# A change to a kernel

A Trainium2 kernel in raw Bass. Each change is traced through the code before it is run; then its result is given, and at the end why.

## The inputs

From the reference program:

~~~python
D_MODEL = 1024
BATCH = 1
SEQ = 512
DEPTH = 2
CTX_LEN = 256
GRID_W = 64
Q_BLOCK = 128
RET_CHUNK = 128
ROPE_BASE = 10000.0
NORM_EPS = 1e-6
N_MOD = 6
RET_HEADS = 4
RET_DK = 128
RET_DV = 256
RET_DECAY_START = 5.0
RET_BWD_OFFSET = 0.5
MLA_HEADS = 8
MLA_Q_RANK = 256
MLA_KV_RANK = 256
MLA_NOPE = 64
MLA_ROPE = 32
MLA_V = 128
GQA_HEADS = 8
GQA_KV_HEADS = 2
GQA_HD = 128
FFN_HIDDEN = ((8 * D_MODEL + 3 * 256 - 1) // (3 * 256)) * 256
RET_W = RET_HEADS * RET_DV
MLA_W = MLA_HEADS * MLA_V
GQA_W = GQA_HEADS * GQA_HD
N_BRANCH = 3
IN_SIZES = (
    RET_HEADS * RET_DK,
    RET_HEADS * RET_DK,
    RET_W,
    RET_W,
    MLA_Q_RANK,
    MLA_KV_RANK,
    MLA_ROPE,
    GQA_W,
    GQA_KV_HEADS * GQA_HD,
    GQA_KV_HEADS * GQA_HD,
    N_BRANCH * D_MODEL,
)
IN_DIM = sum(IN_SIZES)
kernel_name = 'hybrid_ret_mla_gqa_dit_trunk'
_drawn_inputs = setup_inputs
def setup_inputs(seed: int = 0) -> dict:
    key = jax.random.key(seed)
    ks = jax.random.split(key, 22)
    f32 = jnp.float32
    D = D_MODEL
    def normal(k, shape, s=1.0):
        return jax.random.normal(k, shape, f32) * s
    def dense(k, shape, fan_in, gain=1.0):
        return jax.random.normal(k, shape, f32) * (gain * fan_in ** -0.5)
    def norm_gain(k, shape):
        return 1.0 + 0.02 * jax.random.normal(k, shape, f32)
    return {
        'x': normal(ks[0], (BATCH, SEQ, D)),
        'c': normal(ks[1], (BATCH, D)),
        'ctx': normal(ks[2], (BATCH, CTX_LEN, D)),
        'c_ctx': normal(ks[3], (D,)),
        'w_mod': dense(ks[4], (DEPTH, D, N_MOD * D), D, 0.5),
        'b_mod': normal(ks[5], (DEPTH, N_MOD * D), 0.02),
        'g_mix': norm_gain(ks[6], (DEPTH, D)),
        'w_in': dense(ks[7], (DEPTH, D, IN_DIM), D),
        'g_mla_q': norm_gain(ks[8], (DEPTH, MLA_Q_RANK)),
        'g_mla_kv': norm_gain(ks[9], (DEPTH, MLA_KV_RANK)),
        'w_mla_qb': dense(ks[10], (DEPTH, MLA_Q_RANK, MLA_HEADS * (MLA_NOPE + MLA_ROPE)), MLA_Q_RANK),
        'w_mla_kvb': dense(ks[11], (DEPTH, MLA_KV_RANK, MLA_HEADS * (MLA_NOPE + MLA_V)), MLA_KV_RANK),
        'g_gqa_q': norm_gain(ks[12], (DEPTH, GQA_HD)),
        'g_gqa_k': norm_gain(ks[13], (DEPTH, GQA_HD)),
        'w_ret_o': dense(ks[14], (DEPTH, RET_W, D), RET_W),
        'w_mla_o': dense(ks[15], (DEPTH, MLA_W, D), MLA_W),
        'w_gqa_o': dense(ks[16], (DEPTH, GQA_W, D), GQA_W),
        'w_out': dense(ks[17], (DEPTH, D, D), D),
        'g_ffn': norm_gain(ks[18], (DEPTH, D)),
        'w_ffn_in': dense(ks[19], (DEPTH, D, 2 * FFN_HIDDEN), D),
        'w_ffn_out': dense(ks[20], (DEPTH, FFN_HIDDEN, D), FFN_HIDDEN),
        'g_final': norm_gain(ks[21], (D,)),
    }
def setup_inputs(seed=0):
    import zlib
    import numpy as np
    out = dict(_drawn_inputs(seed))
    spreads = {}
    factors = {'g_mix': 8.0,
     'g_mla_q': 8.0,
     'g_mla_kv': 8.0,
     'w_mla_qb': 2.944,
     'g_gqa_q': 8.0,
     'g_gqa_k': 8.0,
     'g_ffn': 6.684,
     'g_final': 2.743}
    for name, (base, spread) in spreads.items():
        noise = np.random.default_rng([zlib.crc32(name.encode()), seed]).standard_normal(out[name].shape)
        drawn = base * np.exp(spread * noise) if base else spread * noise
        out[name] = jnp.asarray(drawn.astype(out[name].dtype))
    for name, factor in factors.items():
        out[name] = (out[name] * factor).astype(out[name].dtype)
    return out
~~~

## The kernel

This version passes the check below. Parts that the changes do not touch are left out, as marked.

~~~python
from contextlib import ExitStack
import numpy as np
import concourse.bass as bass
from concourse import mybir
F32 = mybir.dt.float32
F32R = mybir.dt.float32r
ALU = mybir.AluOpType
ACT = mybir.ActivationFunctionType
AX = mybir.AxisListType
P = 128
D = 1024
LAT = 512
CTX = 256
TOK = LAT + CTX
DEPTH = 2
KT = D // P
# ... lines 17 to 20 left out
MLA_HEADS, MLA_RANK, MLA_NOPE, MLA_ROPE, MLA_V = 8, 256, 64, 32, 128
MLA_QK = MLA_NOPE + MLA_ROPE
RKT = MLA_RANK // P
GQA_HEADS, GQA_KV, GQA_HD = 8, 2, 128
FFN = 2816
# ... lines 26 to 31 stand in the diff
O_RV = O_RK + RET_HEADS * RET_DK
O_RG = O_RV + RET_HEADS * RET_DV
# ... lines 34 to 46 left out
def add(a, b, times=1):
    out = dict(a)
    for name, n in b.items():
# ... lines 50 to 56 stand in the diff
LAG = {"s_rinv": 1, "s_pn": 1, "t_ready": 2, "t_hi": 2, "t_lo": 2, "y_ready": 2, "y_hi": 2, "y_lo": 2}
def attention(nq, first=0, last=0):
# ... lines 59 to 62 left out
def total(*parts):
    out = {}
    for part in parts:
        out = add(out, part)
    return out
def plan():
    phases, now = [], {"f_lo": 2, "y_lo": 1, "m_add": 1}
    def phase(kind, layer, turns, per, once=(), **args):
        nonlocal now
        once = dict(once)
        phases.append(dict(kind=kind, layer=layer, turns=turns, per=per, base=dict(now), once=once, **args))
        now = add(add(now, once), per, turns)
    for layer in range(DEPTH):
        full = layer < DEPTH - 1
        nt = TOK if full else LAT
        nq = nt // P
# ... lines 79 to 85 stand in the diff
            {"chunk": 6, "free0": 3, "free1": 2, "v_stat": 2, "v_std": 2, "v_rstd": 2,
             "v_norm": 4, "v_hi": 5, "v_lo": 5, "tab": 1}, ROPED))
        head = total({"chunk": 2, "free0": 3, "k_ready": 1}, PLAIN, PLAIN, ROPED)
        att = attention(nq)
        phase("mla_first", layer, 0, {}, total(head, head, attention(nq, first=1)), nt=nt)
# ... lines 91 to 97 stand in the diff
        query = total({"chunk": 1, "free0": 1}, NORMED, ROPED)
        phase("gqa_first", layer, 0, {}, total(query, query, attention(nq, first=1)), nt=nt)
# ... lines 100 to 102 left out
        phase("ret", layer, RET_HEADS, total(
            {"chunk": 6, "free0": 4, "free1": 4, "dec": 1, "rs_ready": units, "rs_sd": units,
             "rs_hi": units, "rs_lo": units, "rs_used": units, "v_stat": 1, "v_std": 1, "v_rstd": 1,
# ... lines 106 to 112 stand in the diff
        phase("norm", layer, 0, {}, norm, nt=nt, first=False)
        for g, (t0, n) in enumerate(GROUPS):
# ... lines 115 to 121 stand in the diff
    return phases, now
PHASES, TOTALS = plan()
NCHUNK = TOTALS["chunk"]
class At:
    def __init__(self, ph, i=0, end=False):
        self.base, self.per, self.i = ph["base"], ph["per"], i
        if end:
            self.base, self.i = add(add(ph["base"], ph["once"]), ph["per"], ph["turns"]), 0
    def v(self, name, k=0):
        per = self.per.get(name, 0)
        at = self.base.get(name, 0) + k
        return at + self.i * per if per else at
    def slot(self, k):
        return (self.base.get("chunk", 0) + k) % 2
    def half(self, k):
        return (self.base.get("chunk", 0) + k) // 2 + 1 + self.i * (self.per.get("chunk", 0) // 2)
class Tiles:
    def __init__(self, at, ka, nq, first):
        self.at, self.ka, self.nq, self.first = at, ka, nq, first
    def v(self, name, m):
        n = self.nq // 2 if name[0] == "y" else self.nq
        return self.at.v(name, self.ka * n + m + 1 + (0 if self.first else LAG.get(name, 0)))
# ... lines 144 to 153 left out
def build(nc, a):
    ctx = ExitStack()
    with ctx:
        def sb(name, shape, dt=F32):
            return ctx.enter_context(nc.sbuf_tensor(name, shape, dt))
        sems = {}
        def sem(name):
            if name not in sems:
                sems[name] = ctx.enter_context(nc.semaphore(name))
            return sems[name]
        at = (nc.sbuf_base + 31) // 32 * 32
# ... lines 165 to 170 stand in the diff
        wh, wl = sb("wh", [P, 2, CH], F32R), sb("wl", [P, 2, CH], F32R)
        kh, kl = sb("kh", [P, TOK], F32R), sb("kl", [P, TOK], F32R)
# ... lines 173 to 175 left out
        tmp = sb("tmp", [P, 3, TOK])
# ... lines 177 to 179 left out
        at = (nc.sbuf_base + 31) // 32 * 32
        fence = sb("fence", [P, DEC + 8])
# ... lines 182 to 196 stand in the diff
        mark = sb("mark", [P, 4])
        rs, ri = sb("rs", [P, 6]), sb("ri", [P, 6])
        qsc = sb("qsc", [P, 2, 6])
        ps = ctx.enter_context(nc.psum_tensor("ps", [P, 8 * LAT], F32))
        BANK = LAT
        def home(kind, i, k=0):
# ... lines 203 to 210 left out
        AUX = 2
        TURN = 0
        TRANS = 2 * BANK
# ... lines 214 to 221 stand in the diff
        ptl_f = ptl[:, :, :].rearrange("p a b -> p (a b)")
        xspill = nc.dram_tensor("xspill", (D, TOK), F32, kind="Internal").ap()
# ... lines 224 to 229 stand in the diff
                for s in range(2):
                    sp.wait_ge(sem("w_lo"), 2 * i + (s - 1))
                    src = a["stream"][bass.ds(2 * i + s, 1)].rearrange("a p n -> (a p) n")
                    sp.dma_start(raw[:, s, :], src).then_inc(sem(f"raw_in{s}"), 16)
            sp.wait_ge(sem("out_done"), 16 * KT)
        @block.scalar
        def _(act):
            def split(at, k):
                s = at.slot(k)
                act.wait_ge(sem(f"raw_in{s}"), at.half(k) * 16)
                used = at.v("chunk", k - 1)
                if not isinstance(used, int) or used > 0:
                    act.wait_ge(sem("product"), used)
                act.activation(wh[:, s, :], raw[:, s, :], ACT.Copy).then_inc(sem("w_hi"), 1)
            def plain(at, kc, slot, dst, rows=P, nt=TOK):
                act.wait_ge(sem("product"), at.v("chunk", kc + 1))
# ... lines 246 to 251 left out
                act.wait_ge(sem("product"), at.v("chunk", kc + 1))
# ... lines 253 to 297 left out
                        act.wait_ge(sem("product"), at.v("chunk", 2 * kp + 1))
                        act.wait_ge(sem("v_lo"), at.v("v_lo", kp))
                        act.activation(tmp[0:MLA_QK, 0, 0:nt], pair(0)[0:MLA_QK, 0:nt], ACT.Copy).then_inc(
                            sem("free0"), 1)
# ... lines 302 to 312 left out
            def gqa_query(at, kq, par, nt, layer):
                col = layer * G_LAYER + 2 * KT + 2 * RKT
                def fill(n):
                    if n == 0:
                        split(at, kq + 1)
                    if n == 1:
                        act.wait_ge(sem("product"), at.v("chunk", kq + 1))
                        act.wait_ge(sem("v_lo"), at.v("v_lo", kq))
                        act.activation(tmp[:, 0, 0:nt], pair(0)[:, 0:nt], ACT.Copy, scale=gains[:, col:col + 1])
                        act.activation(tmp[:, 2, 0:nt], pair(0)[:, 0:nt], ACT.Square).then_inc(sem("free0"), 1)
                    if n == 3:
# ... lines 324 to 326 left out
                        act.wait_ge(sem("v_full"), at.v("v_full", kq + 1))
# ... lines 328 to 350 stand in the diff
            for ph in PHASES:
# ... lines 352 to 367 stand in the diff
                        if ph["first"]:
# ... lines 369 to 373 left out
                        act.activation(tmp[:, t % 2, 0:nt], xz[:, t, 0:nt], ACT.Square).then_inc(sem("sq"), 1)
# ... lines 375 to 378 left out
                    act.wait_ge(sem("mod"), at.v("mod"))
# ... lines 380 to 393 left out
                            act.wait_ge(sem("product"), at.v("chunk", 2 * j + k + 1))
# ... lines 395 to 425 left out
                elif kind == "gqa_in":
                    act.wait_ge(sem("free1"), at.v("free1"))
                    act.dma_start(rope[:, :, :], a["rope"][0]).then_inc(sem("tab_in"), 16)
                    for j in range(GQA_KV):
                        split(at, 2 * j + 1)
                        act.wait_ge(sem("product"), at.v("chunk", 2 * j + 1))
                        act.wait_ge(sem("v_lo"), at.v("v_lo", j))
                        act.activation(tmp[:, 0, :], pair(0)[:, :], ACT.Copy)
                        act.activation(tmp[:, 1, :], pair(0)[:, :], ACT.Square).then_inc(sem("free0"), 1)
                        split(at, 2 * j + 2)
                        act.wait_ge(sem("product"), at.v("chunk", 2 * j + 2))
                        act.activation(prob[:, 0, :], pair(1)[:, :], ACT.Copy).then_inc(sem("free1"), 1)
                        std(at, j, TOK, GQA_HD)
                        act.wait_ge(sem("vt"), at.v("vt", j + 1))
                        act.activation(vh[:, j, :], pair(1)[:, :], ACT.Copy).then_inc(sem("vt_hi"), 1)
                        act.wait_ge(sem("v_full"), at.v("v_full", j + 1))
                        act.activation(keys[j][0][:, :], tmp[:, 0, :], ACT.Copy).then_inc(sem("v_hi"), 1)
                elif kind == "merge":
                    act.wait_ge(sem("v_lo"), at.v("v_lo"))
                    act.wait_ge(sem("y_lo"), at.v("y_lo"))
# ... lines 446 to 461 stand in the diff
                        t = At(ph, i)
                        act.dma_start(dec[:, :], a["dec"][bass.ds(i, 1)].rearrange("a p n -> (a p) n")).then_inc(
                            sem("dec_in"), 16)
                        act.wait_ge(sem("v_lo"), t.v("v_lo"))
                        for e in range(2):
                            split(t, e + 1)
                            act.wait_ge(sem("product"), t.v("chunk", e + 1))
                            act.activation(prob[:, e, :], pair(e)[:, :], ACT.Copy).then_inc(sem(f"free{e}"), 1)
                        split(t, 3)
                        act.wait_ge(sem("product"), t.v("chunk", 3))
                        act.activation(tmp[:, 0, 0:nt], pair(0)[:, 0:nt], ACT.Copy).then_inc(sem("free0"), 1)
# ... lines 473 to 479 left out
                            act.wait_ge(sem("product"), t.v("chunk", 5 + e))
# ... lines 481 to 506 left out
                elif kind == "z":
                    act.wait_ge(sem("mg_add"), at.v("mg_add"))
                    for t in range(KT):
                        act.activation(yh[:, t, 0:nt], xz[:, t, 0:nt], ACT.Copy).then_inc(sem("z_hi"), 1)
                    act.wait_ge(sem("z_lo"), at.v("z_lo", KT))
                    load_x(xspill if layer else a["xT"])
                    x_loads += 1
                elif kind == "out":
                    if at.v("chunk") + 2 * turns < NCHUNK:
# ... lines 516 to 526 stand in the diff
                                split(At(ph, i), k + 1)
                        split(At(ph, turns - 1), 1)
# ... lines 529 to 533 left out
                            act.wait_ge(sem("product"), t.v("chunk", 2 * k + 1))
                            act.wait_ge(sem("free1"), t.v("free1", k - 1))
                            act.activation(tmp[:, k, 0:nt], pair(0)[:, 0:nt], ACT.Silu).then_inc(sem("free0"), 1)
                            split(t, 2 * k + 2)
                            act.wait_ge(sem("free1"), t.v("free1", k + 1))
# ... lines 539 to 541 left out
                    act.wait_ge(sem("free0"), at.v("free0"))
                    act.wait_ge(sem("free1"), at.v("free1"))
# ... lines 544 to 546 left out
                        act.activation(tmp[:, t % 2, 0:nt], xz[:, t, 0:nt], ACT.Square).then_inc(sem("sq"), 1)
# ... lines 548 to 555 left out
        def _(dve):
            def split(at, k):
                s = at.slot(k)
                dve.wait_ge(sem("w_hi"), at.v("chunk", k + 1))
                dve.tensor_tensor(wl[:, s, :], raw[:, s, :], wh[:, s, :].bitcast(F32), ALU.subtract).then_inc(
                    sem("w_lo"), 1)
# ... lines 562 to 644 left out
                        dve.wait_ge(sem("free0"), at.v("free0", 3 * kp + 1))
# ... lines 646 to 660 left out
                        dve.wait_ge(sem("free0"), at.v("free0", kq + 1))
# ... lines 662 to 673 left out
            def heads(ph):
                if ph["kind"].startswith("mla"):
                    return (lambda at, kp, par: mla_head(at, kp, par, ph["nt"])), lambda par: lambda n: MLA_QK ** -0.5
                return ((lambda at, kq, par: gqa_query(at, kq, par, ph["nt"])),
# ... lines 678 to 692 stand in the diff
            for ph in PHASES:
                kind, layer, at = ph["kind"], ph["layer"], At(ph)
# ... lines 695 to 706 stand in the diff
                        dve.scalar_tensor_tensor(
                            out=gm[:, j, :, :], in0=mods[:, layer, (3 * j + 1) * KT:(3 * j + 2) * KT, :], scalar=1.0,
                            in1=gains[:, g0 + j * KT:g0 + (j + 1) * KT].unsqueeze(2).to_broadcast([P, KT, 2]),
                            op0=ALU.add, op1=ALU.mult).then_inc(sem("mod"), 1)
                        dve.wait_ge(sem("mod"), at.v("mod", n + 1))
# ... lines 712 to 772 left out
                elif kind == "gqa_in":
                    tabs += 1
                    dve.wait_ge(sem("tab_in"), 16 * tabs)
                    for j in range(GQA_KV):
# ... lines 777 to 784 left out
                        dve.tensor_tensor(vl[:, j, :], pair(1)[:, :], vh[:, j, :].bitcast(F32),
                                          ALU.subtract).then_inc(sem("vt_lo"), 1)
                        dve.wait_ge(sem("v_norm"), at.v("v_norm", j + 1))
                        roped(at, (j, j), j, 0, j + 1, *keys[j], P, 0, TOK)
                elif kind == "merge":
# ... lines 790 to 800 stand in the diff
                                              ALU.mult).then_inc(sem("free1"), 1)
                            if not ph["first"]:
                                dve.wait_ge(sem("free1"), t.v("free1", k + 1))
                                dve.tensor_tensor(z, z, prob[:, k:k + 1, 0:nt], ALU.add).then_inc(sem("mg_add"), 1)
                                dve.wait_ge(sem("mg_add"), t.v("mg_add", k + 1))
# ... lines 806 to 847 left out
                elif kind == "z":
                    for t in range(KT):
                        dve.wait_ge(sem("z_hi"), at.v("z_hi", t + 1))
                        dve.tensor_tensor(yl[:, t, 0:nt], xz[:, t, 0:nt], yh[:, t, 0:nt].bitcast(F32),
                                          ALU.subtract).then_inc(sem("z_lo"), 1)
                    x_loads += 1
                elif kind == "out":
                    dve.wait_ge(sem("m_add"), at.v("m_add"))
                    if ph["mod"] == 2:
                        dve.wait_ge(sem("x_in"), 16 * KT * x_loads)
                    for k in range(2):
# ... lines 859 to 870 stand in the diff
                                ins = dve.scalar_tensor_tensor(
# ... lines 872 to 879 stand in the diff
                            turn(i)
# ... lines 881 to 890 left out
                            dve.wait_ge(sem("free0"), t.v("free0", k + 1))
                            dve.wait_ge(sem("product"), t.v("chunk", 2 * k + 2))
                            dve.wait_ge(sem("f_lo"), t.v("f_lo", k - 1))
                            dve.tensor_tensor(prob[:, k, 0:nt], pair(1)[:, 0:nt], tmp[:, k, 0:nt],
                                              ALU.mult).then_inc(sem("free1"), 1)
# ... lines 896 to 918 left out
                pool.memset(mark[:, k:k + 1], 0.0).then_inc(sem("f_lo"), 1)
            pool.memset(mark[:, 2:3], 0.0).then_inc(sem("y_lo"), 1)
            pool.memset(mark[:, 3:4], 0.0).then_inc(sem("m_add"), 1)
# ... lines 922 to 955 left out
                                sem("f_lo"), 1)
        @block.tensor
        def _(pe):
            def three(outs, lhs, rhs, start, stop):
                for n, (w, x) in enumerate(((0, 0), (0, 1), (1, 0))):
                    for out, cols in outs:
                        ins = pe.matmul(out, lhs[w], rhs[x](cols), start=start and n == 0, stop=stop and n == 2)
                return ins
            def project(at, kc, slot, kfree, mov, kts, nt, cut, rows=P, kt0=0, ktn=None, done=True, piece=False, late={}):
                s = at.slot(kc)
                if kfree is not None and (at.base.get(f"free{slot}", 0) + kfree > 0 or not isinstance(at.i, int)):
                    pe.wait_ge(sem(f"free{slot}"), at.v(f"free{slot}", kfree))
# ... lines 968 to 975 stand in the diff
                if done:
                    ins.then_inc(sem("product"), 1)
                return ins
            H = [lambda k, c, x=x: x[:, k, c[0]:c[1]] for x in (hh, hl)]
            Y = [lambda k, c, x=x: x[:, k, c[0]:c[1]] for x in (yh, yl)]
            R = [[lambda k, c, j=j, x=x: ranks[:, j, x, k, c[0]:c[1]] for x in range(2)] for j in range(2)]
            whole = lambda kt: slice(kt * P, (kt + 1) * P)
# ... lines 983 to 1020 left out
            def values(c, m, vpar):
# ... lines 1022 to 1024 left out
                for s in range(st):
                    ins = three([(ps[:, OUTS:OUTS + 2 * P], None)],
# ... lines 1027 to 1045 stand in the diff
                    s = at.slot(c0 + 1)
                    if n == 0:
                        project(at, c0, 0, 3 * kp, R[0], RKT, nt,
                                lambda kt: slice(kt * P, kt * P + MLA_QK), rows=MLA_QK)
                    if n == 1:
                        pe.wait_ge(sem("free0"), at.v("free0", 3 * kp + 1))
# ... lines 1052 to 1054 left out
                        pe.wait_ge(sem("w_lo"), at.v("chunk", c0 + 2))
# ... lines 1056 to 1061 left out
                        pe.wait_ge(sem("free0"), at.v("free0", 3 * kp + 2))
# ... lines 1063 to 1068 left out
                        ins.then_inc(sem("product"), 1)
                return fill
            def gqa_query(at, kq, nt):
                def fill(n):
# ... lines 1073 to 1075 left out
                    if n == 2:
                        pe.wait_ge(sem("free0"), at.v("free0", kq + 1))
                        for j in range(nt // P):
                            ins = pe.matmul(ps[:, QSUM + j:QSUM + j + 1], tmp[:, 2, j * P:(j + 1) * P],
                                            ones[:, 0:1], start=True, stop=True)
                        ins.then_inc(sem("v_stat"), 1)
# ... lines 1082 to 1084 left out
                return fill
            def heads(ph):
# ... lines 1087 to 1103 stand in the diff
                        for r0, r1 in ranges(nt):
                            ins = pe.matmul(pair(AUX)[:, r0:r1], ones[:, :], tmp[:, t % 2, r0:r1], start=t == 0,
                                            stop=t == KT - 1)
                        ins.then_inc(sem("sq_used"), 1)
# ... lines 1108 to 1119 left out
                    pe.wait_ge(sem("free0"), at.v("free0", 3))
# ... lines 1121 to 1138 left out
                    pe.wait_ge(sem("free0"), at.v("free0"))
                    attend(at, 0, 1, nt, heads(ph)[1], last=True)
                elif kind == "gqa_in":
                    pe.wait_ge(sem("m_add"), at.v("m_add"))
                    for j in range(GQA_KV):
# ... lines 1144 to 1149 left out
                        pe.wait_ge(sem("free0"), at.v("free0", j + 1))
                        stats(at, tmp, (1,), TOK, j)
                        pe.wait_ge(sem("free1"), at.v("free1", j + 1))
                        for tt in range(TOK // P):
                            ins = pe.transpose(pair(1)[:, tt * P:(tt + 1) * P], prob[:, 0, tt * P:(tt + 1) * P],
                                               ident[:, :])
                        ins.then_inc(sem("vt"), 1)
                    pe.wait_ge(sem("v_norm"), at.v("v_norm", GQA_KV))
                    rotate(0, P)
                elif kind == "merge":
                    pe.wait_ge(sem("v_lo"), at.v("v_lo"))
                    pe.wait_ge(sem("y_lo"), at.v("y_lo"))
# ... lines 1162 to 1172 stand in the diff
                    units = 8 if nt > LAT else 6
                    with pe.Fori(0, turns) as i:
# ... lines 1175 to 1180 left out
                        pe.wait_ge(sem("free1"), t.v("free1", 1))
# ... lines 1182 to 1187 left out
                        pe.wait_ge(sem("free0"), t.v("free0", 2))
                        rotate(0, P, 4 * BANK)
                        project(t, 4, 0, 2, H, KT, nt, whole)
                        pe.wait_ge(sem("free1"), t.v("free1", 2))
# ... lines 1192 to 1210 left out
                        for u in range(units):
# ... lines 1212 to 1216 left out
                            for e in range(2):
                                ins = three([(pair(e)[:, r0:r1], None)],
# ... lines 1219 to 1221 left out
                            ins.then_inc(sem("rs_used"), 1)
                        for e in range(2):
                            pe.wait_ge(sem(f"free{e}"), t.v(f"free{e}", 4))
                        for r0, r1 in ranges(nt):
                            for e, x in enumerate((tmp[:, 0, r0:r1], prob[:, 2, r0:r1])):
# ... lines 1227 to 1243 stand in the diff
                        for k in range(2):
# ... lines 1245 to 1275 left out
def stream_of(w):
    out = np.zeros((NCHUNK, P, CH), np.float32)
    n = 0
    def put(m, at=0, step=P):
        nonlocal n
        kt, cols = m.shape[0] // P, m.shape[1]
        out[n].reshape(P, CH // step, step)[:, :kt, at:at + cols] = m.reshape(kt, P, cols).transpose(1, 0, 2)
        n += 1
# ... lines 1284 to 1293 stand in the diff
        for k in range(2):
            put(col(O_KR, 0, MLA_ROPE)[k * D // 2:(k + 1) * D // 2], at=MLA_NOPE)
        for h in range(MLA_HEADS):
# ... lines 1297 to 1316 stand in the diff
            put(col(O_RQ, h))
# ... lines 1318 to 1336 stand in the diff
def kernel(**inputs):
# ... lines 1338 to 1344 left out
    arrays = {
        "xT": np.ascontiguousarray(np.concatenate([w["x"][0], w["ctx"][0]], 0).T),
        "cvec": np.ascontiguousarray(np.stack([tiles(w["c"][0]), tiles(w["c_ctx"])], 2)),
        "bmod": np.ascontiguousarray(np.stack([tiles(b) for b in w["b_mod"]], 1)),
        "gains": np.ascontiguousarray(np.concatenate(gains, 1)),
        "stream": stream_of(w),
        "rope": np.stack([rope_table(RET_DK, 0), rope_table(MLA_ROPE, MLA_NOPE)]),
# ... lines 1352 to 1358 stand in the diff
         for name, x in arrays.items()}
# ... lines 1360 to 1363 left out
~~~

## The check

Each version is built for the chip and then run in the instruction-level simulator with its race detector on. The run must end, and the outputs must be finite and agree with the reference within bounds. A version can fail by a data race, a semaphore race, a deadlock, NaN or inf, wrong values, a read of memory that it has not written, or a refusal by the build. The simulator fills memory that was never written with NaN and refuses most reads of bytes that still belong to an earlier tile.

## Change 1, to the kernel above

~~~diff
--- before.py
+++ after.py
@@ -26,6 +26,7 @@
 FT = FFN // P
 GROUPS = [(0, 8), (8, 8), (16, 6)]
 N_MOD = 6
+EARLY = 2 * KT
 CH = KT * P
 O_RQ = 0
 O_RK = O_RQ + RET_HEADS * RET_DK
@@ -50,7 +51,7 @@
         out[name] = out.get(name, 0) + n * times
     return out
 PLAIN = {"e_hi": 1}
-VECTOR = {"m_row": 1, "m_fold": 1, "m_add": 1}
+VECTOR = {"m_in": 1, "m_prod": 1, "m_row": 1, "m_fold": 1, "m_add": 1}
 VALUES = {"vt": 1, "vt_hi": 1, "vt_lo": 1}
 ROPED = {"v_perm": 1, "v_c": 1, "v_s": 1, "v_full": 1, "v_hi": 1, "v_lo": 1}
 NORMED = {"v_stat": 1, "v_std": 1, "v_rstd": 1, "v_norm": 1}
@@ -79,7 +80,7 @@
         units = 8 if full else 6
         norm = {"sq": KT, "sq_used": KT, "n_std": 1, "n_rstd": 1, "n_t1": KT, "n_hi": KT, "n_full": KT, "n_lo": KT}
         if layer == 0:
-            phase("mod", layer, KT, total({"chunk": 2}, *[VECTOR] * 2))
+            phase("mod", layer, 0, {}, {"m_prod": 4, "m_row": 4, "m_fold": 1, "m_add": 1})
         phase("mods", layer, 0, {}, {"mod": 1 + layer}, gains=range(1 + layer))
         phase("norm", layer, 0, {}, norm, nt=TOK, first=True)
         phase("mla_in", layer, 0, {}, total(
@@ -91,7 +92,7 @@
         phase("mla", layer, MLA_HEADS // 2 - 1, total(head, head, att, att), nt=nt)
         phase("mla_last", layer, 0, {}, attention(nq, last=1), nt=nt)
         nmod = 1 - layer
-        merge = total({"chunk": 4 + 2 * nmod, "free0": 2, "free1": 2, "mg_add": 2}, *[VECTOR] * (2 * nmod))
+        merge = total({"chunk": 4, "free0": 2, "free1": 2, "mg_add": 2}, *[VECTOR] * (2 * nmod))
         phase("merge", layer, KT // 2, add(merge, {"mg_add": -2}), nt=nt, first=True, nmod=nmod, j0=2 * KT)
         phase("gqa_in", layer, 0, {}, total(
             {"tab": 1}, *[total({"chunk": 2, "free0": 1, "free1": 1}, VALUES, ROPED, NORMED)] * GQA_KV))
@@ -106,7 +107,7 @@
              "v_norm": 2, "v_full": 2, "v_hi": 2, "v_lo": 2}, ROPED, ROPED, VALUES), nt=nt)
         phase("merge", layer, KT // 2, merge, nt=nt, first=False, nmod=nmod, j0=4 * KT)
         phase("z", layer, 0, {}, {"z_hi": KT, "z_lo": KT}, nt=nt)
-        phase("out", layer, KT // 2, total({"chunk": 2 + 2 * nmod, "free0": 1, "free1": 1}, *[VECTOR] * (2 * nmod)),
+        phase("out", layer, KT // 2, total({"chunk": 2, "free0": 1, "free1": 1}, *[VECTOR] * (2 * nmod)),
               nt=nt, kt=KT, mod=2, nmod=nmod, j0=5 * KT, home=0)
         if layer == 0:
             phase("mods", layer, 0, {}, {"mod": 1}, gains=(1,))
@@ -115,7 +116,7 @@
             phase("ffn", layer, n // 2, {"chunk": 4, "free0": 2, "free1": 2, "f_hi": 2, "f_lo": 2},
                   nt=nt)
             nmod = 2 - 2 * layer
-            phase("out", layer, KT // 2, total({"chunk": 2 + 2 * nmod, "free0": 1, "free1": 1},
+            phase("out", layer, KT // 2, total({"chunk": 2, "free0": 1, "free1": 1},
                                                *[VECTOR] * (2 * nmod)),
                   nt=nt, kt=n, mod=5, nmod=nmod, j0=2 * KT * g, home=1)
     phase("final", DEPTH - 1, 0, {}, {}, nt=LAT)
@@ -165,6 +166,8 @@
         arena = sb("arena", [P, KT * TOK + 8])
         xz = nc.alloc_sbuf_tensor_at("xz", [P, KT, TOK], F32, offset=at)
         ranks = nc.alloc_sbuf_tensor_at("ranks", [P, 2, 2, RKT, TOK], F32R, offset=at)
+        at = (nc.sbuf_base + 31) // 32 * 32
+        early = nc.alloc_sbuf_tensor_at("early", [P, EARLY, CH], F32, offset=at)
         hh, hl = sb("hh", [P, KT, TOK], F32R), sb("hl", [P, KT, TOK], F32R)
         yh, yl = sb("yh", [P, KT, TOK], F32R), sb("yl", [P, KT, TOK], F32R)
         raw = sb("raw", [P, 2, CH])
@@ -182,15 +185,15 @@
         dec = nc.alloc_sbuf_tensor_at("dec", [P, DEC], F32, offset=at)
         k2h = nc.alloc_sbuf_tensor_at("k2h", [P, TOK], F32R, offset=at)
         k2l = nc.alloc_sbuf_tensor_at("k2l", [P, TOK], F32R, offset=at + 4 * TOK)
+        mraw = nc.alloc_sbuf_tensor_at("mraw", [P, CH], F32, offset=at)
         keys, queries = ((kh, kl), (k2h, k2l)), ((qh, ql), (q2h, q2l))
+        tmp_f = tmp[:, :, :].rearrange("p a b -> p (a b)")
         perm = sb("perm", [P, 2, P])
         ident, ones = sb("ident", [P, P]), sb("ones", [P, P])
         eps = sb("eps", [P, 1])
         gains = sb("gains", [P, NGAIN])
         bmod = sb("bmod", [P, DEPTH, N_MOD * KT])
         cvec, csil = sb("cvec", [P, KT, 2]), sb("csil", [P, KT, 2])
-        cs = sb("cs", [P, KT, 4], F32R)
-        fold = sb("fold", [4, 2])
         mods = sb("mods", [P, DEPTH, N_MOD * KT, 2])
         gm = sb("gm", [P, 2, KT, 2])
         mx, nm = sb("mx", [P, 6]), sb("nm", [P, 6])
@@ -214,8 +217,8 @@
         OUTS = TRANS + TOK
         SCORES = (4 * BANK, 6 * BANK)
         QSUM = TOK
-        ROW = (5 * BANK, 6 * BANK)
-        FOLD = 7 * BANK
+        ROW = 5 * BANK
+        FOLD = (6 * BANK, 7 * BANK)
         vh_f = vh[:, :, :].rearrange("p a b -> p (a b)")
         vl_f = vl[:, :, :].rearrange("p a b -> p (a b)")
         pth_f = pth[:, :, :].rearrange("p a b -> p (a b)")
@@ -224,6 +227,8 @@
         block = ctx.enter_context(nc.Block())
         @block.sync
         def _(sp):
+            for j in range(EARLY):
+                sp.dma_start(early[:, j, :], a["wmod"][j]).then_inc(sem(f"early{j // 4}"), 16)
             for s in range(2):
                 sp.dma_start(raw[:, s, :], a["stream"][s]).then_inc(sem(f"raw_in{s}"), 16)
             with sp.Fori(1, NCHUNK // 2) as i:
@@ -328,23 +333,24 @@
                         act.activation(queries[par][0][:, 0:nt], tmp[:, 0, 0:nt], ACT.Copy).then_inc(
                             sem("v_hi"), 1)
                 return fill
-            def mod_row(at, kc, km):
-                act.wait_ge(sem("product"), at.v("chunk", kc + 1))
-                act.activation(tmp[0:4, 2, (km % 2) * P:(km % 2 + 1) * P],
-                               ps[0:4, ROW[km % 2]:ROW[km % 2] + P], ACT.Copy).then_inc(sem("m_row"), 1)
+            def mod_load(at, km, j):
+                act.dma_start(mraw[:, :], a["wmod"][bass.ds(j, 1)].rearrange("a p n -> (a p) n")).then_inc(
+                    sem("m_in"), 16)
+            def mod_row(at, km):
+                act.wait_ge(sem("m_prod"), at.v("m_prod", km + 1))
+                act.activation(tmp[0:2, 2, (km % 2) * P:(km % 2 + 1) * P], ps[0:2, ROW:ROW + P],
+                               ACT.Copy).then_inc(sem("m_row"), 1)
             def load_x(src):
                 for t in range(KT):
                     act.dma_start(xz[:, t, :], src[t * P:(t + 1) * P, :]).then_inc(sem("x_in"), 16)
             act.dma_start(cvec[:, :, :], a["cvec"]).then_inc(sem("c_in"), 16)
             for dst, name in ((gains[:, :], "gains"), (bmod[:, :, :], "bmod"), (perm[:, :, :], "perm"),
-                              (ident[:, :], "ident"), (fold[:, :], "fold")):
+                              (ident[:, :], "ident")):
                 act.dma_start(dst, a[name]).then_inc(sem("const_in"), 16)
             load_x(a["xT"])
             act.wait_ge(sem("c_in"), 16)
             act.activation(csil[:, :, :], cvec[:, :, :], ACT.Silu).then_inc(sem("c_silu"), 1)
-            act.wait_ge(sem("c_silu"), 1)
-            act.activation(cs[:, :, 0:2], csil[:, :, :], ACT.Copy).then_inc(sem("c_hi"), 1)
-            act.wait_ge(sem("const_in"), 80)
+            act.wait_ge(sem("const_in"), 64)
             act.wait_ge(sem("eps_set"), 1)
             split(At(PHASES[0]), 0)
             x_loads = 1
@@ -352,16 +358,14 @@
                 kind, layer, at, end = ph["kind"], ph["layer"], At(ph), At(ph, end=True)
                 nt, turns = ph.get("nt"), ph["turns"]
                 if kind == "mod":
-                    def turn(t):
-                        for k in range(2):
-                            split(t, k + 1)
-                            mod_row(t, k, k)
-                    turn(At(ph, 0))
-                    with act.Fori(1, turns) as i:
-                        turn(At(ph, i))
+                    for g in range(EARLY // 4):
+                        act.wait_ge(sem("m_prod"), g + 1)
+                        act.activation(tmp_f[0:2, g * BANK:(g + 1) * BANK], ps[0:2, (4 + g) * BANK:(5 + g) * BANK],
+                                       ACT.Copy).then_inc(sem("m_row"), 1)
                 elif kind == "norm":
                     if layer == 0 and ph["first"]:
                         act.wait_ge(sem("x_in"), 16 * KT)
+                        act.wait_ge(sem("m_fold"), 1)
                     elif at.v("free0"):
                         act.wait_ge(sem("free0"), at.v("free0"))
                         act.wait_ge(sem("free1"), at.v("free1"))
@@ -446,16 +450,17 @@
                     with act.Fori(0, turns) as i:
                         t = At(ph, i)
                         for k in range(2):
-                            c = k * (2 + ph["nmod"])
+                            c = 2 * k
+                            if ph["nmod"]:
+                                mod_load(t, k, 2 * i + (ph["j0"] + k))
                             split(t, c + 1)
                             act.wait_ge(sem("product"), t.v("chunk", c + 1))
                             act.wait_ge(sem("free1"), t.v("free1", k - 1))
                             act.activation(tmp[:, k, 0:nt], pair(0)[:, 0:nt],
                                            ACT.Sigmoid).then_inc(sem("free0"), 1)
+                            if ph["nmod"]:
+                                mod_row(t, k)
                             split(t, c + 2)
-                            if ph["nmod"]:
-                                mod_row(t, c + 1, k)
-                                split(t, c + 3)
                 elif kind == "ret":
                     act.wait_ge(sem("free1"), at.v("free1"))
                     with act.Fori(0, turns) as i:
@@ -516,11 +521,13 @@
                         with act.Fori(0, turns) as i:
                             t = At(ph, i)
                             for k in range(2):
-                                c = k * (1 + ph["nmod"])
-                                for r in range(ph["nmod"]):
-                                    split(t, c + r + 1)
-                                    mod_row(t, c + r, k * ph["nmod"] + r)
-                                split(t, c + ph["nmod"] + 1)
+                                for km in range(k * ph["nmod"], (k + 1) * ph["nmod"]):
+                                    mod_load(t, km, 2 * ph["nmod"] * i + (ph["j0"] + ph["home"] * N_MOD * KT + km))
+                                    if km == k * ph["nmod"]:
+                                        split(t, k + 1)
+                                    mod_row(t, km)
+                                if not ph["nmod"]:
+                                    split(t, k + 1)
                     else:
                         with act.Fori(0, turns - 1) as i:
                             for k in range(2):
@@ -678,15 +685,12 @@
                         lambda par: lambda n: qsc[:, par, n:n + 1])
             def mod_add(at, km, layer, j):
                 dve.wait_ge(sem("m_fold"), at.v("m_fold", km + 1))
-                dve.tensor_tensor(mods[:, layer, bass.ds(j, 1), :], ps[:, FOLD:FOLD + 2].unsqueeze(1),
+                dve.tensor_tensor(mods[:, layer, bass.ds(j, 1), :], ps[:, FOLD[km % 2]:FOLD[km % 2] + 2].unsqueeze(1),
                                   bmod[:, layer, bass.ds(j, 1)].unsqueeze(2).to_broadcast([P, 1, 2]),
                                   ALU.add).then_inc(sem("m_add"), 1)
             dve.memset(ones[:, :], 1.0).then_inc(sem("ones_set"), 1)
             dve.memset(eps[:, :], EPS).then_inc(sem("eps_set"), 1)
-            dve.wait_ge(sem("c_hi"), 1)
-            dve.tensor_tensor(cs[:, :, 2:4], csil[:, :, :], cs[:, :, 0:2].bitcast(F32), ALU.subtract).then_inc(
-                sem("c_lo"), 1)
-            dve.wait_ge(sem("const_in"), 80)
+            dve.wait_ge(sem("const_in"), 64)
             split(At(PHASES[0]), 0)
             x_loads = 1
             tabs = 0
@@ -695,12 +699,10 @@
                 nt, turns = ph.get("nt"), ph["turns"]
                 g0 = layer * G_LAYER
                 if kind == "mod":
-                    with dve.Fori(0, turns) as i:
-                        for k in range(2):
-                            split(At(ph, i), k + 1)
-                            if k:
-                                for r in range(2):
-                                    mod_add(At(ph, i), r, 0, 2 * i + r)
+                    dve.wait_ge(sem("m_fold"), 1)
+                    dve.tensor_tensor(mods[:, 0, 0:EARLY, :], ps[:, 0:2 * EARLY].rearrange("p (j u) -> p j u", u=2),
+                                      bmod[:, 0, 0:EARLY].unsqueeze(2).to_broadcast([P, EARLY, 2]),
+                                      ALU.add).then_inc(sem("m_add"), 1)
                 elif kind == "mods":
                     dve.wait_ge(sem("m_add"), at.v("m_add"))
                     for n, j in enumerate(ph["gains"]):
@@ -790,11 +792,11 @@
                     with dve.Fori(0, turns) as i:
                         t = At(ph, i)
                         for k in range(2):
-                            c = k * (2 + ph["nmod"])
-                            for r in range(2 + ph["nmod"]):
+                            c = 2 * k
+                            for r in range(2):
                                 split(t, c + r + 1)
                             dve.wait_ge(sem("free0"), t.v("free0", k + 1))
-                            dve.wait_ge(sem("product"), t.v("chunk", c + 2 + ph["nmod"]))
+                            dve.wait_ge(sem("product"), t.v("chunk", c + 2))
                             z = xz[:, bass.ds(2 * i + k, 1), 0:nt]
                             dve.tensor_tensor(z if ph["first"] else prob[:, k:k + 1, 0:nt],
                                               pair(1)[:, 0:nt].unsqueeze(1), tmp[:, k:k + 1, 0:nt],
@@ -859,12 +861,12 @@
                         dve.wait_ge(sem(f"free{k}"), at.v(f"free{k}"))
                     def turn(i, last=False):
                         t = At(ph, i)
-                        step = 1 + ph["nmod"]
                         for k in range(2):
-                            for r in range(step):
-                                if not (last and k == 1):
-                                    split(t, k * step + r + 1)
-                            dve.wait_ge(sem("product"), t.v("chunk", (k + 1) * step))
+                            if not (last and k == 1):
+                                split(t, k + 1)
+                            if ph["nmod"] == 2:
+                                mod_add(t, 2 * k, ph["home"], 4 * i + (ph["j0"] + 2 * k))
+                            dve.wait_ge(sem("product"), t.v("chunk", k + 1))
                             for u, (r0, r1) in enumerate(ranges(nt)):
                                 m = ph["mod"] * KT + k
                                 scalar = mods[:, layer, bass.ds(2 * i + m, 1), u:u + 1].rearrange("p a b -> p (a b)")
@@ -872,8 +874,8 @@
                                     out=xz[:, bass.ds(2 * i + k, 1), r0:r1], in0=pair(k)[:, r0:r1].unsqueeze(1),
                                     scalar=scalar, in1=xz[:, bass.ds(2 * i + k, 1), r0:r1], op0=ALU.mult, op1=ALU.add)
                             ins.then_inc(sem(f"free{k}"), 1)
-                            for r in range(ph["nmod"]):
-                                km = k * ph["nmod"] + r
+                            if ph["nmod"]:
+                                km = (k + 1) * ph["nmod"] - 1
                                 mod_add(t, km, ph["home"], 2 * ph["nmod"] * i + (ph["j0"] + km))
                     if at.v("chunk") + 2 * turns < NCHUNK:
                         with dve.Fori(0, turns) as i:
@@ -968,8 +970,8 @@
                 pe.wait_ge(sem("w_lo"), at.v("chunk", kc + 1))
                 for kt in range(kts):
                     g = kt0 + kt
-                    if kt in late:
-                        pe.wait_ge(sem(late[kt][0]), late[kt][1])
+                    if g in late:
+                        pe.wait_ge(sem(late[g][0]), late[g][1])
                     outs = [(pair(slot)[0:rows, r0:r1], (r0, r1)) for r0, r1 in ranges(nt)]
                     ins = three(outs, [w[:, s, cut(kt if piece else g)] for w in (wh, wl)],
                                 [lambda c, x=x: x(g, c) for x in mov], g == 0, g == (ktn or kts) - 1)
@@ -1027,19 +1029,17 @@
                                 [v[:, vpar, (v0 + s) * P:(v0 + s + 1) * P] for v in (vh, vl)],
                                 [lambda c, x=x: x[:, s, :] for x in (pth, ptl)], s == 0, s == st - 1)
                 ins.then_inc(sem("y_ready"), 1)
-            def mod_row(at, kc, km):
-                s = at.slot(kc)
-                pe.wait_ge(sem("w_lo"), at.v("chunk", kc + 1))
+            def mod_row(at, km):
+                pe.wait_ge(sem("m_in"), at.v("m_in", km + 1) * 16)
                 for kt in range(KT):
-                    for w in (wh, wl):
-                        ins = pe.matmul(ps[0:4, ROW[km % 2]:ROW[km % 2] + P], cs[:, kt, :], w[:, s, whole(kt)],
-                                        start=kt == 0 and w is wh, stop=kt == KT - 1 and w is wl)
-                ins.then_inc(sem("product"), 1)
+                    ins = pe.matmul(ps[0:2, ROW:ROW + P], csil[:, kt, :], mraw[:, whole(kt)], start=kt == 0,
+                                    stop=kt == KT - 1)
+                ins.then_inc(sem("m_prod"), 1)
             def mod_fold(at, km):
                 pe.wait_ge(sem("m_row"), at.v("m_row", km + 1))
-                pe.wait_ge(sem("m_add"), at.v("m_add", km))
-                pe.matmul(ps[:, FOLD:FOLD + 2], tmp[0:4, 2, (km % 2) * P:(km % 2 + 1) * P], fold[:, :],
-                          start=True, stop=True).then_inc(sem("m_fold"), 1)
+                pe.wait_ge(sem("m_add"), at.v("m_add", km - 1))
+                pe.matmul(ps[:, FOLD[km % 2]:FOLD[km % 2] + 2], tmp[0:2, 2, (km % 2) * P:(km % 2 + 1) * P],
+                          ident[0:2, 0:2], start=True, stop=True).then_inc(sem("m_fold"), 1)
             def mla_head(at, kp, nt):
                 c0 = 2 * kp
                 def fill(n):
@@ -1087,17 +1087,25 @@
                 if ph["kind"].startswith("mla"):
                     return (lambda at, kp: mla_head(at, kp, ph["nt"])), MLA_QK
                 return (lambda at, kq: gqa_query(at, kq, ph["nt"])), P
-            pe.wait_ge(sem("c_lo"), 1)
+            pe.wait_ge(sem("c_silu"), 1)
+            pe.wait_ge(sem("const_in"), 64)
             pe.wait_ge(sem("ones_set"), 1)
             for ph in PHASES:
                 kind, layer, at = ph["kind"], ph["layer"], At(ph)
                 nt, turns = ph.get("nt"), ph["turns"]
                 if kind == "mod":
-                    with pe.Fori(0, turns) as i:
-                        for k in range(2):
-                            mod_row(At(ph, i), k, k)
-                        for k in range(2):
-                            mod_fold(At(ph, i), k)
+                    for g in range(EARLY // 4):
+                        pe.wait_ge(sem(f"early{g}"), 64)
+                        for j in range(4 * g, 4 * g + 4):
+                            for kt in range(KT):
+                                ins = pe.matmul(ps[0:2, 4 * BANK + j * P:4 * BANK + (j + 1) * P], csil[:, kt, :],
+                                                early[:, j, whole(kt)], start=kt == 0, stop=kt == KT - 1)
+                        ins.then_inc(sem("m_prod"), 1)
+                    pe.wait_ge(sem("m_row"), EARLY // 4)
+                    for j in range(EARLY):
+                        ins = pe.matmul(ps[:, 2 * j:2 * j + 2], tmp_f[0:2, j * P:(j + 1) * P], ident[0:2, 0:2],
+                                        start=True, stop=True)
+                    ins.then_inc(sem("m_fold"), 1)
                 elif kind in ("norm", "final"):
                     for t in range(KT):
                         pe.wait_ge(sem("sq"), at.v("sq", t + 1))
@@ -1162,11 +1170,10 @@
                     with pe.Fori(0, turns) as i:
                         t = At(ph, i)
                         for k in range(2):
-                            c = k * (2 + ph["nmod"])
-                            project(t, c, 0, k, H, KT, nt, whole)
+                            project(t, 2 * k, 0, k, H, KT, nt, whole)
                             if ph["nmod"]:
-                                mod_row(t, c + 1, k)
-                            project(t, c + 1 + ph["nmod"], 1, k, Y, KT, nt, whole)
+                                mod_row(t, k)
+                            project(t, 2 * k + 1, 1, k, Y, KT, nt, whole)
                             if ph["nmod"]:
                                 mod_fold(t, k)
                 elif kind == "ret":
@@ -1227,17 +1234,22 @@
                                 ins = pe.matmul(pair(AUX)[:, r0:r1], ones[:, :], x, start=e == 0, stop=e == 1)
                         ins.then_inc(sem("v_stat"), 1)
                 elif kind == "out":
-                    name, kts, step = ("z_lo" if ph["mod"] == 2 else "f_lo"), ph["kt"], 1 + ph["nmod"]
+                    name, kts = ("z_lo" if ph["mod"] == 2 else "f_lo"), ph["kt"]
                     pe.wait_ge(sem(name), at.v(name, 1 - kts))
                     late = {kt: (name, at.v(name, kt + 1 - kts)) for kt in range(1, kts)}
                     with pe.Fori(0, turns) as i:
                         t = At(ph, i)
                         for k in range(2):
-                            for r in range(ph["nmod"]):
-                                mod_row(t, k * step + r, k * ph["nmod"] + r)
-                            project(t, (k + 1) * step - 1, k, 0, Y, kts, nt, whole, late=late)
-                            for r in range(ph["nmod"]):
-                                mod_fold(t, k * ph["nmod"] + r)
+                            for r in range(2):
+                                project(t, k, k, None if r else 0, Y, kts // 2, nt, whole, kt0=r * kts // 2, ktn=kts,
+                                        done=r == 1, late=late)
+                                if ph["nmod"] == 2:
+                                    mod_row(t, 2 * k + r)
+                                    mod_fold(t, 2 * k + r)
+                                elif ph["nmod"] and r == 0:
+                                    mod_row(t, k)
+                            if ph["nmod"] == 1:
+                                mod_fold(t, k)
                 elif kind == "ffn":
                     with pe.Fori(0, turns) as i:
                         t = At(ph, i)
@@ -1284,10 +1296,6 @@
     for layer in range(DEPTH):
         win = w["w_in"][layer]
         col = lambda o, k=0, c=P: win[:, o + k * P:o + k * P + c]
-        mod = lambda lay, j: put(w["w_mod"][lay][:, j * P:(j + 1) * P])
-        if layer == 0:
-            for j in range(2 * KT):
-                mod(0, j)
         for o in (O_CQ, O_CKV):
             for k in range(RKT):
                 put(col(o, k))
@@ -1297,20 +1305,18 @@
             step = MLA_NOPE + MLA_V
             put(w["w_mla_qb"][layer][:, h * MLA_QK:(h + 1) * MLA_QK])
             put(w["w_mla_kvb"][layer][:, h * step:(h + 1) * step], step=256)
-        def merge(branch, name, group):
+        def merge(branch, name):
             for m in range(KT):
                 put(col(O_GATE + branch * D, m))
-                if layer == 0:
-                    mod(0, group * KT + m)
                 put(w[name][layer][:, m * P:(m + 1) * P])
-        merge(1, "w_mla_o", 2)
+        merge(1, "w_mla_o")
         for kv in range(GQA_KV):
             put(col(O_GK, kv))
             put(col(O_GV, kv))
         for h in range(GQA_HEADS // GQA_KV):
             for kv in range(GQA_KV):
                 put(col(O_GQ, kv * (GQA_HEADS // GQA_KV) + h))
-        merge(2, "w_gqa_o", 3)
+        merge(2, "w_gqa_o")
         for h in range(RET_HEADS):
             for e in range(2):
                 put(col(O_RV, 2 * h + e))
@@ -1318,19 +1324,14 @@
             put(col(O_RK, h))
             for e in range(2):
                 put(col(O_RG, 2 * h + e))
-        merge(0, "w_ret_o", 4)
+        merge(0, "w_ret_o")
         for m in range(KT):
-            if layer == 0:
-                mod(0, 5 * KT + m)
             put(w["w_out"][layer][:, m * P:(m + 1) * P])
         for g, (t0, tiles) in enumerate(GROUPS):
             for t in range(t0, t0 + tiles):
                 for half in range(2):
                     put(w["w_ffn_in"][layer][:, half * FFN + t * P:half * FFN + (t + 1) * P])
             for m in range(KT):
-                if layer == 0:
-                    for r in range(2):
-                        mod(1, 2 * KT * g + 2 * m + r)
                 put(w["w_ffn_out"][layer][t0 * P:(t0 + tiles) * P, m * P:(m + 1) * P])
     assert n == NCHUNK
     return out
@@ -1352,7 +1353,8 @@
         "perm": np.ascontiguousarray(np.stack([perm_table(RET_DK, 0), perm_table(MLA_ROPE, MLA_NOPE)], 1)),
         "ident": np.eye(P, dtype=np.float32),
         "dec": decay_table(),
-        "fold": np.concatenate([np.eye(2), np.eye(2)]).astype(np.float32),
+        "wmod": np.ascontiguousarray(w["w_mod"].reshape(DEPTH, KT, P, N_MOD * KT, P).transpose(
+            0, 3, 2, 1, 4).reshape(DEPTH * N_MOD * KT, P, CH)),
     }
     nc = bacc.Bacc("TRN2", target_bir_lowering=False, num_devices=1, dynamic_dma_scratch_size=1024)
     a = {name: nc.dram_tensor(f"in_{name}", x.shape, mybir.dt.from_np(x.dtype), kind="ExternalInput").ap()
~~~

### Trace

1. The hunks in order.
   - Constant `EARLY` = 16. `VECTOR` gains `m_in` and `m_prod`.
   - Plan: "mod" becomes a one-off (`m_prod` 4, `m_row` 4, `m_fold` 1, `m_add` 1); merge has 4 chunks a turn and out has 2.
   - SBUF: `early` [128,16,1024] F32 is laid over what follows `arena` (hh, hl, yh), and `mraw` [128,1024] over the fence region (dec, k2h, k2l). `cs` and `fold` go.
   - PSUM: `ROW` is bank 5, `FOLD` banks 6 and 7.
   - Sync: 16 loads on `early0..3`. Scalar: `mod_load`, new `mod_row`, const count 64, a norm wait on `m_fold`, new merge and out orders.
   - Vector: mod, merge, out and `mod_add` by parity. Tensor: `late` keyed by `g`, `mod_row` in fp32, fold by `ident[0:2,0:2]`, out projected in two halves.
   - Host: modulation leaves the stream and enters as `wmod`.

2. Extent of `early`. It is 16·1024·4 = 65536 B. hh and hl take 24576 B each, yh and yl another 49152 B, so `early` plus at most 31 B of rounding ends inside yh, short of yl. The same `alloc_sbuf_tensor_at` form already lays xz and ranks on arena. The difference is that `early` is placed before the tensors that cover it; nothing printed says the call moves the base.

3. Is `early` complete when read? Each `early{j // 4}` receives four DMAs of 16, and PE does `pe.wait_ge(sem(f"early{g}"), 64)`. The Trainium skill's DMA page says only the full increment shows the data landed; 64 is the full sum of the four, so no partial count can stand in.

4. Is `early` overwritten too soon? ACT's norm now waits `m_fold` 1. PE increments it after all `m_prod` matmuls, and the TensorE page states that matmuls complete in program order. DVE waits the same `m_fold` in "mod". Normalised data needs mods, which DVE holds behind `m_add`, so hl and later yh come after too. The added line carries this alias.

5. Mod numbers. For g=0, j 0..3 write bank 4 columns 0..511; g=3 ends at column 4096 of `ps`, exactly its size. Four accumulation groups run one after another in a bank, so a later start clears bits, not finished data. ACT copies bank 4+g after `m_prod` g+1, while PE is in another bank. `tmp_f` needs 2048 of 2304 columns. PE waits `m_row` 4, then writes `ps[:, 0:32]`, bank 0. Each fold takes [2,128] against [2,2] and gives [128,2]. DVE adds `bmod` with shape [128,16,2] on all operands. Base `m_add` is 1 from the pool memset, so 2 afterwards; "mods" waits 2.

6. Could PE overwrite bank 0 before DVE reads it? The first project has no free0 wait and chunk 0 was split early. It needs normalised input, however, which needs gm, which follows `m_add`. The exact waits are not printed, but waits that carry this data dependence likely hold PE back.

7. Constants. Four names remain in the loop: 4·16 = 64, matching the DVE, ACT and PE waits. PE's new wait covers `ident`, and `c_silu` covers `csil`. A pool wait, if any, is not printed.

8. Stream counts. The initial split handles chunk 0 and mla_in begins at base 0. Merge gives 4 turns·4 = 16 chunks against 8·2 puts; out gives 8 against 8. These counts match, so `n == NCHUNK` holds, and all removed counts are even, so `slot` and `half` keep parity.

9. Merge, i=0. ACT loads mraw (k=0), splits c+1, waits product c+1, writes the sigmoid, then waits `m_prod` 5. PE: project 0, wait `m_in` 16, mod_row, project 1, fold waits `m_row` 5 and `m_add` 1. DVE splits c+1 and c+2; the second needs ACT's split after `mod_row`, which needs only PE's mod_row. No circle. At k=1 ACT has passed `m_prod` 5, so overwriting mraw is safe. Turn 1, k=0: fold waits `m_add` 4−1 = 3, the first add, which read bank 6. Turn 3, k=1 waits 2+6 = 8, the seventh value after the sixth add: that sixth add read bank 7, the target. `ROW` is single, yet each mod_row follows the fold that waited for ACT's copy.

10. Does mraw meet live k2h, k2l or dec? mraw covers 4096 B: all 3072 B of k2h and 1024 B of k2l. ACT enters merge only after `act.wait_ge(sem("v_lo"), at.v("v_lo"))` and `y_lo`; the final `y_lo` follows the last value product, itself after the last scores. After ret, the last `v_lo` follows the products built from dec. Later k2h writes and dec loads are issued by ACT past the last `m_prod` wait.

11. Out with nmod=1. PE projects kt 0..3, does mod_row in bank 5, projects 4..7, increments product, folds. The accumulation in pair(k) stays open over other banks only; the PSUM page limits a start's clearing to its own bank. `cut(g)` and `x(g, c)` use the global index, start is g==0 and stop g==7; `late[g]` now gives the second half its own waits. With kts=6 the halves are 0..2 and 3..5.

12. Out with nmod=2, turn 0, k=0. ACT: load 0, split 1, row 0, load 1, row 1. PE: half, row 0, fold 0, half, row 1, fold 1. DVE: split 1, add 0, product, multiply, add 1. Fold 0 waits base−1, fold 1 waits base. In k=1, fold 2 waits base+1, that is add 0, already issued. Does split 1 hang on a product not yet made? It needs only base+0. The last trip, i=3, has km 3 and index 12+3 = 15 within its group; three groups make 48 columns.

13. wmod layout: transpose (0,3,2,1,4) gives [layer, j, p, kt, c]; block 48·home+j and `whole(kt)` select the right weights. fp32 products need no hi/lo rows. DVE's merge `mod_add` call lies in omitted lines.

14. No fault follows from the printed lines. The riskiest new access is the 64 KiB `early` load over hh, hl and yh, closed by `act.wait_ge(sem("m_fold"), 1)`; the next is mraw over the keys, closed by the `v_lo` and `y_lo` waits. The forecast is that the version should pass, with some doubt left for the omitted pool code and the allocator.

Verdict before the run: it passes the check (chance of passing: 82 in 100).

### Result

The version passed the check.

## Why change 1 passed

A near version failed with a data race:

~~~text
RaceCondition: Single-core race (core 0)
WRITE(tmp) without proper synchronization with prior op WRITE(tmp) which is Activation instruction #16, but this WRITE is only synchronized with Activation instructions through #14.
Prior Instruction I-125 : ACT Activation wait:S[m_prod]>=1 out=[dt.float32@tmp_set:[[2304, 2], [1, 512]]] in=[dt.float32@ps_set+2048:[[4096, 2], [1, 512]], 0, 1, 0] func=ActivationFunctionType.Copy  update:S[m_row]++1
Current Instruction I-133 : ACT Activation wait:S[x_in]>=128 out=[dt.float32@tmp_set:[[2304, 128], [1, 768]]] in=[dt.float32@xz_49_set:[[6144, 128], [1, 768]], 0, 1, 0] func=ActivationFunctionType.Square  update:S[sq]++1
~~~

From that version to this one:

~~~diff
--- before.py
+++ after.py
@@ -366,4 +366,5 @@
                     if layer == 0 and ph["first"]:
                         act.wait_ge(sem("x_in"), 16 * KT)
+                        act.wait_ge(sem("m_fold"), 1)
                     elif at.v("free0"):
                         act.wait_ge(sem("free0"), at.v("free0"))
@@ -1038,6 +1039,6 @@
                 pe.wait_ge(sem("m_row"), at.v("m_row", km + 1))
                 pe.wait_ge(sem("m_add"), at.v("m_add", km - 1))
-                pe.transpose(ps[:, FOLD[km % 2]:FOLD[km % 2] + 2], tmp[0:2, 2, (km % 2) * P:(km % 2 + 1) * P],
-                             ident[0:2, 0:2]).then_inc(sem("m_fold"), 1)
+                pe.matmul(ps[:, FOLD[km % 2]:FOLD[km % 2] + 2], tmp[0:2, 2, (km % 2) * P:(km % 2 + 1) * P],
+                          ident[0:2, 0:2], start=True, stop=True).then_inc(sem("m_fold"), 1)
             def mla_head(at, kp, nt):
                 c0 = 2 * kp
@@ -1103,5 +1104,6 @@
                     pe.wait_ge(sem("m_row"), EARLY // 4)
                     for j in range(EARLY):
-                        ins = pe.transpose(ps[:, 2 * j:2 * j + 2], tmp_f[0:2, j * P:(j + 1) * P], ident[0:2, 0:2])
+                        ins = pe.matmul(ps[:, 2 * j:2 * j + 2], tmp_f[0:2, j * P:(j + 1) * P], ident[0:2, 0:2],
+                                        start=True, stop=True)
                     ins.then_inc(sem("m_fold"), 1)
                 elif kind in ("norm", "final"):
~~~

The place most easily broken is `tmp`. In "mod", ACT makes four copies of two rows each into `tmp_f[0:2, g * BANK:(g + 1) * BANK]`, together columns 0..2047, and PE's folds read them. The first norm then has ACT write `Square` into `tmp[:, t % 2, 0:nt]`, columns 0..767 and 768..1535 on all 128 partitions.

Without the added `act.wait_ge(sem("m_fold"), 1)`, that norm waits only on `x_in`, which the input DMAs raise and which says nothing of the copies. The message shows this: I-125, with `S[m_prod]>=1`, reads `ps_set+2048` (bank 4, so g = 0) and writes 512 columns. I-133, with `S[x_in]>=128`, writes 768 columns over them. It is synchronized only through #14, and the copy is #16.

The wait closes it. PE raises `m_fold` after `pe.wait_ge(sem("m_row"), EARLY // 4)`, so 1 implies four finished copies. It also follows the last fold, so PE's reads are done; that second hazard is not named by the message.

The deciding rule comes from the message: two overlapping writes by one engine, matmuls apart, need an order carried by a completion, not by issue order. `early` has another guard: `mods` waits `m_add`, and ACT's norm waits `mod`, likely before the omitted writes to hh.

On a chip. No chip run of this version is shown, and a pass in the simulator leaves that open.

The trace in hindsight. The forecast was right, but the trace credits the deciding line to the wrong buffer. Step 4 quotes the `m_fold` wait, then says "The added line carries this alias"; the `m_add` to `mod` chain, which the same step names, likely holds `early`, while the line is needed for `tmp`. Step 14 repeats this with "closed by `act.wait_ge(sem("m_fold"), 1)`". Step 5 counts 2048 of 2304 columns in `tmp_f`, but no step sets the norm's squares, columns 0..1535, against them.

Steps 6, 7, 10 and 13 rest partly on omitted lines, and step 2 on an unseen allocator. The pass settles those doubts for the simulator only. The other counts hold when recomputed: 65536 B, 64 on `const_in`, `m_add` 2 after "mod", 48 columns.

To carry over. When a phase is rewritten to use a shared scratch buffer in SBUF, check the next phase's first writes to it by compute instructions: a wait (or, for the same engine's own accesses, an explicit drain) must carry completion of the earlier writes and reads, even when the same engine makes both writes.
